# A change to a kernel

A Trainium2 kernel in Tile. Each change is traced through the code before it is run; then its result is given, and at the end why.

## The inputs

From the reference program:

~~~python
D_MODEL = 1024
BATCH = 1
SEQ = 2048
DEPTH = 1
DEC_BATCH = 8
DEC_SEQ = 8
PAST_LEN = 16384
PAGE_SIZE = 128
MIX_WIDTH = D_MODEL
SGU_WIDTH = MIX_WIDTH // 2
SGU_GROUPS = 8
SGU_GROUP_DIM = SGU_WIDTH // SGU_GROUPS
SGU_CHUNK = 128
RET_WIDTH = MIX_WIDTH - SGU_WIDTH
RET_HEADS = 4
RET_DK = RET_WIDTH // RET_HEADS
RET_DV = RET_WIDTH // RET_HEADS
RET_CHUNK = 128
ROPE_THETA = 10000.0
PLE_DIM = 256
RMS_EPS = 1e-6
LN_EPS = 1e-5
IN_WIDTH = 3 * SGU_WIDTH + RET_HEADS * (2 * RET_DK + 2 * RET_DV)
kernel_name = "hybrid_sgu_retention_decode_step"
_drawn_inputs = setup_inputs
def setup_inputs(seed: int = 0) -> dict:
    key = jax.random.key(seed)
    ks = jax.random.split(key, 16)
    f32 = jnp.float32
    nrm = lambda k, shape, s: jax.random.normal(k, shape, f32) * s
    return {
        "x_prompt": nrm(ks[0], (BATCH, SEQ, D_MODEL), 1.0),
        "x_sample": nrm(ks[1], (DEC_BATCH, DEC_SEQ, D_MODEL), 1.0),
        "state_ret": nrm(ks[2], (DEPTH, DEC_BATCH, RET_HEADS, RET_DK, RET_DV), 0.5),
        "p_prompt": nrm(ks[3], (DEPTH, BATCH, SEQ, PLE_DIM), 1.0),
        "p_sample": nrm(ks[4], (DEPTH, DEC_BATCH, DEC_SEQ, PLE_DIM), 1.0),
        "w_in": nrm(ks[5], (DEPTH, D_MODEL, IN_WIDTH), D_MODEL ** -0.5),
        "w_out": nrm(ks[6], (DEPTH, MIX_WIDTH, D_MODEL), MIX_WIDTH ** -0.5),
        "norm_pre": 1.0 + nrm(ks[7], (DEPTH, D_MODEL), 0.05),
        "norm_post": 1.0 + nrm(ks[8], (DEPTH, D_MODEL), 0.05),
        "sgu_w": nrm(ks[9], (DEPTH, SGU_GROUPS, SGU_CHUNK, SGU_CHUNK), SGU_CHUNK ** -0.5),
        "sgu_b": 1.0 + nrm(ks[10], (DEPTH, SGU_GROUPS, SGU_CHUNK), 0.1),
        "sgu_ln": 1.0 + nrm(ks[11], (DEPTH, SGU_WIDTH), 0.05),
        "ret_gn": 1.0 + nrm(ks[12], (DEPTH, RET_HEADS * RET_DV), 0.05),
        "w_ple_proj": nrm(ks[13], (DEPTH, PLE_DIM, D_MODEL), PLE_DIM ** -0.5),
        "w_ple_gate": nrm(ks[14], (DEPTH, D_MODEL, D_MODEL), D_MODEL ** -0.5),
    }
def setup_inputs(seed=0):
    import zlib
    import numpy as np
    out = dict(_drawn_inputs(seed))
    spreads = {}
    factors = {}
    for name, (base, spread) in spreads.items():
        noise = np.random.default_rng([zlib.crc32(name.encode()), seed]).standard_normal(out[name].shape)
        drawn = base * np.exp(spread * noise) if base else spread * noise
        out[name] = __import__('jax').numpy.asarray(drawn.astype(out[name].dtype))
    for name, factor in factors.items():
        out[name] = (out[name] * factor).astype(out[name].dtype)
    return out
~~~

## The kernel

This version passes the check below. Parts that the changes do not touch are left out, as marked.

~~~python
import heapq
import math
from contextlib import ExitStack
import numpy as np
import concourse.bacc as bacc
import concourse.bass as bass
import concourse.tile as tile
from concourse import bass_utils, mybir
from concourse._compat import with_exitstack
F32 = mybir.dt.float32
F32R = mybir.dt.float32r
BF16 = mybir.dt.bfloat16
# ... lines 13 to 15 left out
P = 128
D = 1024
KD = 8
NT = 16
TS = 64
SB = 8
SL = 8
PAST = 16384
HEADS = 4
DK = 128
G = 8
# ... lines 27 to 30 left out
SAMPLE = NT
GAMMA = [1.0 - 2.0 ** (-5.0 - h) for h in range(HEADS)]
PH_T = 104
PH_S = 114
PH_U = 74
PH_O = 138
LAG_L = 14
LAG_O = 30
LAG_D = 12
LAG_W = 14
WARM = 36
# ... lines 42 to 47 stand in the diff
        self.count = 0
        self.live = []
        self.seq = 0
        self.events = []
    def at(self, count, fn):
        self.seq += 1
        heapq.heappush(self.events, (count, self.seq, fn))
    def later(self, lag, fn):
        self.at(self.count + lag, fn)
    def start(self, gen, lag=0):
        self.seq += 1
        item = [self.count + lag, self.seq, gen]
        self.live.append(item)
        return item
# ... lines 62 to 79 left out
        while item in self.live:
# ... lines 81 to 85 left out
def hybrid_step(ctx: ExitStack, tc: tile.TileContext, a: dict):
    nc = tc.nc
    V, S, GP, PE, SY = nc.vector, nc.scalar, nc.gpsimd, nc.tensor, nc.sync
    const = ctx.enter_context(tc.tile_pool(name="const", bufs=1))
    ring = ctx.enter_context(tc.tile_pool(name="ring", bufs=SLOTS))
    work = ctx.enter_context(tc.tile_pool(name="work", bufs=2))
    ps_main = ctx.enter_context(tc.tile_pool(name="ps_main", bufs=4, space=bass.MemoryType.PSUM))
    ps_side = ctx.enter_context(tc.tile_pool(name="ps_side", bufs=4, space=bass.MemoryType.PSUM))
    dram = ctx.enter_context(tc.tile_pool(name="dram", bufs=1, space=bass.MemoryType.DRAM))
    uid = [0]
    def name(s):
        uid[0] += 1
        return f"{s}_{uid[0]}"
    def slot(label, shape, dt=F32):
        return ring.tile(shape, dt, tag="slot", name=name(label))
    def wtile(shape, dt=F32):
        return slot("W", shape, dt)
    def xhalves(shape, dt=F32, label="X"):
        return [slot(label, shape, dt) for _ in range(2)]
    def t2k(shape, dt=F32):
        return slot("t2", shape, dt)
    def t1k(shape, dt=F32):
        return slot("t1", shape, dt)
    def block_rows(n):
        return work.tile([P, D], F32, tag="bt", name=name("bt"), bufs=2)[0:n]
    def tiny(w):
        return work.tile([P, w], F32, tag="tiny", name=name("ti"), bufs=16)
    def zbank():
        return ps_main.tile([P, 512], F32, tag="z", name=name("z"))
# ... lines 115 to 123 stand in the diff
    factors = const.tile([P, 3], F32, name="factors")
    for i, v in enumerate((0.5, math.sqrt(GELU_A), GELU_C)):
        GP.memset(factors[:, i : i + 1], v)
    nhalf = const.tile([P, 2], F32, name="nhalf")
    GP.memset(nhalf, -0.5)
    zero = const.tile([P, P], BF16, name="zero")
    GP.memset(zero, 0.0)
    warm = const.tile([P, 1], F32, name="warm")
# ... lines 132 to 137 stand in the diff
    def store(dst, src, q=None):
        st.later(LAG_D, lambda: (q or SY).dma_start(out=dst, in_=src))
    def blocks(tile_, src, n):
        parts = src if isinstance(src, list) else [src]
        out = tile_.rearrange("p (b k r) -> p b k r", b=4, r=32)
        by_k, k = out.rearrange("p b k r -> p k b r"), 0
        for part in parts:
            nk = part.shape[1] // P
            V.transpose(out=by_k[:, k : k + nk], in_=part.rearrange("p (k b r) -> p k b r", b=4, r=32))
            k += nk
        return out
    def scatter(dst, src, n, qu=None):
        def go(q):
            (qu or SY).dma_start(
# ... lines 152 to 156 left out
        st.pe = True
        PE.matmul(out, lhsT=l, rhs=r, start=start, stop=stop, skip_group_check=again)
    def weight_pass(specs):
        table, steps = {}, []
        for spec in specs:
            cell = []
            def load(spec=spec, cell=cell):
                raw = wtile([P, 512])
                SY.dma_start(out=raw, in_=spec[2])
                cell.append(raw)
            def high(spec=spec, cell=cell):
                raw, sc = cell[0], spec[3]
                hi = wtile([P, 512], F32R)
                if sc is None:
                    S.copy(out=hi, in_=raw)
                else:
                    S.activation(out=hi, in_=raw, func=AF.Copy, scale=sc)
                cell.append(hi)
            def low(spec=spec, cell=cell):
                (raw, hi), sc = cell, spec[3]
                lo = wtile([P, 512], F32R)
                if sc is None:
                    V.tensor_tensor(out=lo, in0=raw, in1=f(hi), op=ALU.subtract)
                else:
                    V.scalar_tensor_tensor(out=lo, in0=raw, scalar=sc, in1=f(hi), op0=ALU.mult, op1=ALU.subtract)
                table[spec[0], spec[1]] = (hi, lo)
                cell.clear()
            steps.append((load, high, low))
        return table, steps
    def fill(steps, counts):
        for (load, high, low), c in zip(steps, counts):
            st.at(c - LAG_W, load)
            st.at(c, high)
            st.at(c + 3, low)
    def in_specs(groups):
        return [(g, k, a["w_in"][g, k], npre[:, k : k + 1]) for g in groups for k in range(KD)]
    def split_cols(raw, t, eng):
        out = []
        for h in range(2):
            r = raw[h]
            if t == SAMPLE:
                cat = slot("A", [P, 4, P], F32R)
                hi, lo, ops = cat[:, :, 0:TS], cat[:, :, TS:P], (cat,)
            else:
                hi, lo = ops = slot("A", [P, 4, P], F32R), slot("A", [P, 4, P], F32R)
            if len(r.shape) == 4:
                hi, lo = (o.rearrange("p k (a r) -> p a k r", r=32) for o in (hi, lo))
# ... lines 204 to 208 left out
    def load_xT(t):
        src = a["xsT"] if t == SAMPLE else a["xT"][t]
        raw = xhalves([P, 4, np_(t)])
        for h in range(2):
            SY.dma_start(out=raw[h], in_=src[:, 4 * h : 4 * h + 4, :])
        return raw
    def load_tok(t):
        src = a["xs"] if t == SAMPLE else a["x"][t]
        raw = xhalves([P, 512])
# ... lines 218 to 220 left out
    def main_mms(t, ops, table, g, ks, bank):
# ... lines 222 to 224 left out
        for i, k in enumerate(ks):
            first, last = i == 0, i == n - 1
# ... lines 227 to 234 left out
    def result_of(t, bank):
        yield 1
        if t != SAMPLE:
            return bank
        c = t2k([TS, 512])
        S.copy(out=c, in_=bank[TS:P, :])
        yield 3
        V.tensor_tensor(out=c, in0=bank[0:TS, :], in1=c, op=ALU.add)
        yield 3
        return c
    def rms_scale(out, ssq, n, scale):
        GP.tensor_scalar(out=out, in0=ssq, scalar1=scale, scalar2=RMS_EPS, op0=ALU.mult, op1=ALU.add)
        GP.tensor_tensor(out=out, in0=out, in1=nhalf[0:n, 0:1], op=ALU.pow)
    sgu = {}
    def sgu_weights():
        raw = xhalves([P, 4, P])
# ... lines 251 to 262 left out
        lnw = work.tile([P, 512], F32, tag="lc", name="lnw", bufs=1)
        SY.dma_start(out=lnw, in_=a["sgu_ln"])
        sgu["ln"] = lnw
    def sgu_weights_sample():
        raw = t2k([TS, G, TS])
        SY.dma_start(out=raw, in_=a["sguT_s"])
        yield 16
        V.tensor_tensor(out=raw, in0=raw, in1=mask_s.unsqueeze(1).broadcast_to([TS, G, TS]), op=ALU.mult)
# ... lines 271 to 274 left out
        S.activation(out=g, in_=src, func=AF.Square, scale=rsall[0:n, t, 4:5])
        yield 4
        V.scalar_tensor_tensor(out=g, in0=g, scalar=1.0, in1=src, op0=ALU.add, op1=ALU.mult)
        yield 4
        S.activation(out=g, in_=g, func=AF.Tanh, scale=rsall[0:n, t, 5:6])
        yield 4
        V.scalar_tensor_tensor(out=g, in0=g, scalar=1.0, in1=src, op0=ALU.add, op1=ALU.mult)
# ... lines 282 to 284 left out
    def s_post(t, part, bank):
        n = np_(t)
        src = yield from result_of(t, bank)
        rsh, s2 = rsall[0:n, t, 3:4], rsall[0:n, t, 2:3]
# ... lines 289 to 346 left out
    def sgu_batch(b):
        whi, wlo = sgu["w"]
        vh, vl = sbatch.pop(("v", b))
        us = [sbatch.pop(("u", 2 * b + j)) for j in range(2)]
# ... lines 351 to 375 left out
    def sgu_sample(uu):
# ... lines 377 to 388 left out
        scatter(mixT[SAMPLE][:, :, 0:4, :], blocks(t2k([TS, 512]), uu, TS), TS)
    def rms_of_x(t, tok):
        n = np_(t)
# ... lines 392 to 396 left out
        acc = tiny(1)[0:n]
        GP.tensor_tensor(out=acc, in0=acc2[:, 0:1], in1=acc2[:, 1:2], op=ALU.add)
        GP.tensor_scalar(out=acc, in0=acc, scalar1=1.0 / D, scalar2=RMS_EPS, op0=ALU.mult, op1=ALU.add)
        GP.tensor_tensor(out=r, in0=acc, in1=nhalf[0:n, 0:1], op=ALU.pow)
        GP.tensor_tensor(out=rsall[0:n, t, 3:6], in0=factors[0:n], in1=r.broadcast_to([n, 3]), op=ALU.mult)
# ... lines 402 to 412 stand in the diff
        t1, t2 = t2k([P, 4, 2, 64])[0:n], t2k([P, 4, 2, 64])[0:n]
        cosb = cs[0:n, 0:64].unsqueeze(1).broadcast_to([n, 8, 64])
        sinb = cs[0:n, 64:128].unsqueeze(1).broadcast_to([n, 8, 64])
        V.scalar_tensor_tensor(out=t1.rearrange("p x y c -> p (x y) c"), in0=v8, scalar=rs, in1=cosb, op0=ALU.mult, op1=ALU.mult)
        V.scalar_tensor_tensor(out=t2.rearrange("p x y c -> p (x y) c"), in0=v8, scalar=rs, in1=sinb, op0=ALU.mult, op1=ALU.mult)
        yield 6
        qk = t2k([P, 4, 2, 64])[0:n]
        GP.tensor_tensor(out=qk[:, :, 0, :], in0=t1[:, :, 0, :], in1=t2[:, :, 1, :], op=ALU.subtract)
        GP.tensor_tensor(out=qk[:, :, 1, :], in0=t1[:, :, 1, :], in1=t2[:, :, 0, :], op=ALU.add)
        qk = qk.rearrange("p x y c -> p x (y c)")
# ... lines 423 to 428 stand in the diff
        scatter(qkT, bt, n)
        yield max(0, base + PH_T - LAG_L - st.count)
        raw = t2k([P, n // 32, 4, 32])
        SY.dma_start(out=raw, in_=qkT.rearrange("a p k r -> p a k r"))
        yield LAG_L
# ... lines 434 to 443 stand in the diff
        g = t1k([P, 256])[0:n]
# ... lines 445 to 459 stand in the diff
            yield 0
        yield 1
        s = t1k([P, 2, n])[0:n]
        V.tensor_tensor(out=s, in0=ps, in1=msk, op=ALU.mult)
        ret["S", t] = s
    def r_norm(t, pr, ps, g):
        n = np_(t)
        smp = t == SAMPLE
# ... lines 468 to 477 left out
        GP.tensor_tensor(out=fc, in0=mv[:, :, 1], in1=epsd[smp][:, hs], op=ALU.add)
        GP.tensor_tensor(out=fc, in0=fc, in1=nhalf[0:n], op=ALU.pow)
        GP.tensor_scalar(out=fc, in0=fc, scalar1=rsall[0:n, t, 3:4], scalar2=None, op0=ALU.mult)
        yield 6
        o = t1k([P, 2, P])[0:n]
        for h in range(2):
            V.tensor_scalar(
                out=o[:, h, :], in0=ps[:, h, :], scalar1=mv[:, h, 0:1], scalar2=fc[:, h : h + 1],
                op0=ALU.subtract, op1=ALU.mult,
            )
        yield 3
        GP.tensor_tensor(out=o, in0=o, in1=g.rearrange("p (h e) -> p h e", h=2), op=ALU.mult)
        yield 4
# ... lines 491 to 496 stand in the diff
        for h in range(2):
# ... lines 498 to 503 stand in the diff
            S.copy(out=new, in_=pu)
        else:
            for h in range(2):
                V.scalar_tensor_tensor(
                    out=new[:, h, :], in0=old[:, h, :], scalar=GAMMA[2 * pr + h] ** P, in1=pu[:, h, :],
                    op0=ALU.mult, op1=ALU.add,
                )
        if t == NT - 1:
            yield 2
            for h in range(2):
                S.mul(out=new[:, h, :], in_=new[:, h, :], mul=GAMMA[2 * pr + h] ** -P)
            store(a["o_stp"][:, 2 * pr : 2 * pr + 2, :], new)
        else:
            ret["st"] = new
# ... lines 518 to 524 stand in the diff
            if t > 0:
                mm(po[:, h, :], T[:, h, :], old[:, h, :], True, False)
                yield 0
            mm(po[:, h, :], s[:, h, :], v[:, h, :], t == 0, True)
            yield 0
        yield from r_norm(t, pr, po, g)
    def r_sample_state(pr):
        ret["maskq"] = wtile([P, SB, TS])
        SY.dma_start(out=ret["maskq"], in_=a["maskq"])
        for h in range(2):
            sts, split = [], []
            for q in range(2):
                s = wtile([P, 4, P])
                SY.dma_start(out=s, in_=a["state"][2 * pr + h, q])
                yield 20
                S.mul(out=s, in_=s, mul=GAMMA[2 * pr + h] ** SL)
                sts.append(s)
                for j in range(2):
                    c = wtile([P, 2, 2, P], F32R)
                    i = s[:, 2 * j : 2 * j + 2, :]
                    S.copy(out=c[:, :, 0, :], in_=i)
                    yield 3
                    V.tensor_tensor(out=c[:, :, 1, :], in0=i, in1=f(c[:, :, 0, :]), op=ALU.subtract)
                    split.append(c)
            yield 4
            ret["sst", h] = (sts, split)
    def masked_queries(qs):
        out = []
        for q in range(2):
            z = wtile([P, 4, 2, TS], F32R)
            for i in range(2):
                GP.tensor_tensor(
                    out=z[:, :, i, :],
                    in0=f(qs[:, i, :]).unsqueeze(1).broadcast_to([P, 4, TS]),
                    in1=ret["maskq"][:, 4 * q : 4 * q + 4, :],
                    op=ALU.mult,
                )
            out.append(z)
# ... lines 563 to 568 stand in the diff
        for h in range(2):
            qs = wtile([P, 2, TS], F32R)
            S.copy(out=qs[:, 0, :], in_=T[:, h, :])
            yield 2
            V.tensor_tensor(out=qs[:, 1, :], in0=T[:, h, :], in1=f(qs[:, 0, :]), op=ALU.subtract)
            zs.append((yield from masked_queries(qs)))
        yield LAG_O
        s = ret.pop(("S", t))
        po = sbank().rearrange("p (h s e) -> p h s e", h=2, s=2)
        for h in range(2):
            split = ret["sst", h][1]
            for b in range(SB):
                z = zs[h][b // 4][:, b % 4].rearrange("p s r -> p (s r)")
                mm(po[:, h], z, split[b // 2][:, b % 2], b == 0, b == SB - 1)
# ... lines 583 to 588 left out
        S.copy(out=o, in_=po[TS:P])
        yield 3
        V.tensor_tensor(out=o, in0=po[0:TS], in1=o, op=ALU.add)
        V.tensor_tensor(out=o[:, :, 0, :], in0=o[:, :, 0, :], in1=o[:, :, 1, :], op=ALU.add)
# ... lines 593 to 595 left out
        S.copy(out=kc[0:TS], in_=k)
        S.copy(out=vc[0:TS, 0:2, :], in_=v)
        S.copy(out=vc[TS:P, 0:2, :], in_=v)
        yield 6
        V.tensor_tensor(out=kc[TS:P], in0=k, in1=f(kc[0:TS]), op=ALU.subtract)
        V.tensor_tensor(out=vc[0:TS, 2:4, :], in0=v, in1=f(vc[0:TS, 0:2, :]), op=ALU.subtract)
# ... lines 602 to 611 left out
        todo = [(h, q) for h in range(2) for q in range(2)]
# ... lines 613 to 618 left out
        for h, q in todo:
# ... lines 620 to 625 left out
            sts = ret["sst", h][0][q]
            flat = sts.rearrange("p b e -> p (b e)")
            V.tensor_tensor(out=flat, in0=pu, in1=flat, op=ALU.add)
            store(a["o_sts"][2 * pr + h, q], sts)
            yield 10
    PRODUCTS = {
        "m1": ("A11", "B11", "a"), "m5": ("S1", "T1", "c"), "u2": ("S2", "T2", "a"), "c12": ("S4", "B22", "c"),
# ... lines 633 to 638 stand in the diff
            raw = slot("wraw", [P, 512])
            SY.dma_start(out=raw, in_=src(c, 4 * r + k))
            raws[r, c, k] = raw
        def scaled(r, c, k):
            sc = scale and scale(4 * r + k)
            if sc is not None:
                S.mul(out=raws[r, c, k], in_=raws[r, c, k], mul=sc)
        def job(key, k, raw, needs=(), total=None):
            cell = []
            def high():
                hi = slot("W", [P, 512], F32R)
                S.copy(out=hi, in_=raw())
                cell.append(hi)
            def low():
                lo = slot("W", [P, 512], F32R)
# ... lines 654 to 678 left out
    def fast_fill(jobs, counts):
        for (loads, scales, total, high, low), c in zip(jobs, counts):
            for fn in loads:
                st.at(c - 8 - LAG_W, fn)
            for fn in scales:
                st.at(c - 9, fn)
            if total:
                st.at(c - 7, total)
            st.at(c, high)
            st.at(c + 4, low)
    class Fast:
        first = False
        order = ORDER
        def __init__(self, tiles, tab, source, post, begin, aside, more):
            self.tiles, self.tab, self.source, self.post_, self.begin_ = tiles, tab, source, post, begin
            self.aside, self.more = aside, more
            self.sample = tiles[0] == SAMPLE
            self.raw, self.ops = {}, {}
            self.length = (32 if self.sample else 84) + sum(len(c) for c in aside)
        def load(self):
            for i, h in ((0, 0), (0, 1)) if self.sample else ((0, 0), (1, 0), (1, 1), (0, 1)):
                t = self.tiles[i]
                raw = slot("X", [P, np_(t) // 32, 4, 32])
                SY.dma_start(out=raw, in_=self.source[t].rearrange("a p k r -> p a k r")[:, :, 4 * h : 4 * h + 4, :])
                self.raw[i, h] = raw
        def split(self, key, raw):
            if self.sample:
                cat = slot("A", [P, 4, P], F32R)
# ... lines 707 to 713 stand in the diff
            self.ops[key] = ops
        def total(self, x, y, op):
            out = slot("sum", [P, 4, 4, 32])
            GP.tensor_tensor(out=out, in0=x, in1=y, op=op)
            return out
        def prep(self):
            r = self.raw
            if self.sample:
                yield from self.split("A11", r[0, 0])
                yield 8
                yield from self.split("A12", r[0, 1])
                yield from self.more(self.tiles)
                return
            tot = {}
            sums = {
                "S1": lambda: self.total(r[1, 0], r[1, 1], ALU.add),
                "S2": lambda: self.total(tot["S1"], r[0, 0], ALU.subtract),
                "S4": lambda: self.total(r[0, 1], tot["S2"], ALU.subtract),
                "S3": lambda: self.total(r[0, 0], r[1, 0], ALU.subtract),
            }
            raw = {"A11": r[0, 0], "A22": r[1, 1], "A12": r[0, 1]}
            keys = [PRODUCTS[p][0] for p in self.order]
            todo = [x for x in keys if x in sums]
            for i, x in enumerate(keys):
                if todo:
                    y = todo.pop(0)
                    tot[y] = sums[y]()
                yield from self.split(x, tot[x] if x in tot else raw[x])
                yield 8
            yield from self.more(self.tiles)
        def begin(self):
# ... lines 745 to 752 left out
        def main_pair(self):
            banks, seq, fresh = {}, [], set()
            for i, p in enumerate(self.order):
# ... lines 756 to 758 left out
                for k in range(4):
                    for j in range(3):
                        def go(x=x, y=y, b=b, k=k, j=j, new=new):
# ... lines 762 to 765 left out
                            hi, lo = self.ops[x]
                            wh, wl = self.tab[y, k]
                            mm(banks[b], (hi, hi, lo)[j][:, k, :], (wh, wl, wh)[j], start and new, stop, not new)
                        seq.append((go, None))
# ... lines 770 to 773 left out
        def after(self, p, banks):
            t0, t1 = self.tiles
            c = self.parts = getattr(self, "parts", {})
            yield 1
            def copy(key, b):
                c[key] = slot("C", [P, 512])
                S.copy(out=c[key], in_=banks[b])
# ... lines 781 to 786 stand in the diff
                copy("m5", "c")
            elif p == "u2":
                copy("u2", "a")
            elif p == "c12":
                add("u2", "c", t0, 1)
# ... lines 792 to 801 stand in the diff
            def after(i):
                yield 1
                if i in (1,):
                    return
                b = banks[(0, None, 1, 0)[i]]
                o = slot("C", [TS, 512])
                S.copy(out=o, in_=b[TS:P, :])
                yield 3
                V.tensor_tensor(out=o, in0=b[0:TS, :], in1=o, op=ALU.add)
                if i == 0:
                    c["m1"] = o
                    return
                yield 3
                if i == 2:
                    V.tensor_tensor(out=o, in0=o, in1=c["m1"], op=ALU.add)
                    yield 3
                yield from self.post_(SAMPLE, 1 if i == 2 else 0, o)
            for i, (x, y, b) in enumerate(plan):
                for k in range(4):
                    for j in range(2):
                        def go(i=i, x=x, y=y, b=b, k=k, j=j):
                            self.need(x)
                            first, last = i < 2 and k == 0 and j == 0, k == 3 and j == 1
                            if first:
                                banks[b] = zbank()
                            mm(banks[b], self.ops[x][0][:, k, :], self.tab[y, k][j], first, last, i >= 2)
                        seq.append((go, None))
                seq[-1] = (seq[-1][0], lambda i=i: st.start(after(i)))
# ... lines 830 to 835 stand in the diff
        n = np_(t)
        if part == 0:
            c1["acc", t] = tiny(2)[0:n]
        acc = c1["acc", t]
        c1[part, t] = src
        junk = t2k([P, 512])[0:n]
        S.activation(out=junk, in_=src, func=AF.Square, accum_out=acc[:, part : part + 1])
        if part == 0:
# ... lines 844 to 846 left out
        GP.tensor_tensor(out=r, in0=acc[:, 0:1], in1=acc[:, 1:2], op=ALU.add)
# ... lines 848 to 862 left out
    def c2_begin(tiles):
        def load():
            for t in tiles:
                for g in (1, 0):
                    tl = slot("x2", [P, 512])[0 : np_(t)]
                    SY.dma_start(out=tl, in_=x2d[t][:, 512 * g : 512 * g + 512])
                    c2["x2", t, g] = tl
        st.later(40 if 15 in tiles else 68, load)
    def c2_operands(tiles):
        raws = []
# ... lines 873 to 877 left out
        for t, raw in zip(tiles, raws):
            z = slot("A", [P, 2, 2, P], F32R)
            if t == SAMPLE:
                hi, lo, ops = z[:, 0, :, 0:TS], z[:, 0, :, TS:P], (z[:, 0],)
            else:
                hi, lo = ops = z[:, 0], z[:, 1]
# ... lines 884 to 890 left out
        S.activation(out=th, in_=th, func=AF.Tanh, scale=0.5)
# ... lines 892 to 906 left out
    def ple_products(t, g):
        seq, bank = [], [None]
        for k in range(2):
            for j in range(2 if t == SAMPLE else 3):
                def go(k=k, j=j):
                    ops = c2["p", t]
# ... lines 913 to 920 left out
    class Unit:
        def __init__(self, kind, tiles, tables, pr=None):
            self.kind, self.tiles, self.tab, self.pr = kind, tiles, tables, pr
            self.raw, self.ops = {}, {}
            self.first = False
            full = tiles[0] != SAMPLE
            self.length = {"S": 72 if full else 48, "R": 48 if full else 32, "C": 48 if full else 32}[kind] * len(tiles)
        def load(self):
            for t in self.tiles:
                if self.kind == "C":
                    self.raw[t] = xhalves([P, np_(t) // 32, 4, 32])
                    for h in range(2):
                        src = mixT[t].rearrange("a p k r -> p a k r")[:, :, 4 * h : 4 * h + 4, :]
                        SY.dma_start(out=self.raw[t][h], in_=src)
# ... lines 935 to 943 stand in the diff
                    self.raw["tok", t] = load_tok(t)
        def prep(self):
            for t in self.tiles:
                self.ops[t] = yield from split_cols(self.raw.pop(t), t, GP if self.kind == "S" else V)
                if self.kind == "S":
                    yield 2
                    yield from rms_of_x(t, self.raw["tok", t])
                    if t == SAMPLE:
                        st.start(sgu_weights_sample())
        def begin(self):
            if self.kind == "C":
                t = self.tiles[0]
                def load():
                    c1["tok", t] = load_tok(t)
                st.later(20, load)
        def main(self):
            kind, seq = self.kind, []
            def group(t, ops, g, ks, post, new_bank=zbank):
                bank = [None]
                mms = main_mms(t, ops, self.tab, g, ks, bank)
                first = mms[0]
                def begin():
# ... lines 966 to 984 left out
            elif kind == "C":
                t = self.tiles[0]
                for g in range(2):
                    seq += group(t, opsof(t), g, range(KD), lambda b, g=g: c1_post(t, g, b))
            else:
                t, pr = self.tiles[0], self.pr
                seq += group(t, opsof(t), 3 + 2 * pr, range(KD), lambda b: r_qk(t, pr, b))
                seq += group(t, opsof(t), 4 + 2 * pr, range(KD), lambda b: r_vg(t, pr, b))
            return seq
    class _Lazy:
        def __init__(self, d, k):
            self.d, self.k = d, k
        def __getitem__(self, i):
            return self.d[self.k] if i == 0 else None
    order = list(range(8)) + [SAMPLE] + list(range(8, NT))
    pairs = [[2 * j, 2 * j + 1] for j in range(NT // 2)]
    tabS, fillS = weight_pass(in_specs([1, 0, 2]))
# ... lines 1002 to 1019 stand in the diff
        if tiles[0] == SAMPLE:
            before = [(SAMPLE, 1), (SAMPLE, 0)]
        else:
            t0, t1 = tiles
            before = [(t0, 1), (t1, 1), (t1, 0), (t0, 0)]
        if j == 8:
# ... lines 1026 to 1032 stand in the diff
        c += u.length
    with tc.manual_schedule(engines={ENG.PE, ENG.SP, ENG.Activation, ENG.DVE, ENG.Pool}):
        idle = sbank()
        for _ in range(WARM):
            PE.matmul(idle[:, 0:P], lhsT=zero, rhs=zero, start=True, stop=True)
        u0 = units[0]
        for t in u0.tiles:
            u0.ops[t] = [(slot("A", [P, 4, P], F32R), slot("A", [P, 4, P], F32R)) for _ in range(2)]
        def x_part(t, q):
            s = slice(2 * q, 2 * q + 2)
            raw = t1k([P, 2, P])
            SY.dma_start(out=raw, in_=a["xT"][t, :, s, :])
            hi, lo = u0.ops[t][q // 2]
# ... lines 1046 to 1048 left out
        for q in range(4):
            for j in range(2):
                load, high, low = fillS[2 * q + j]
# ... lines 1052 to 1057 left out
            x_part(u0.tiles[2], q)
# ... lines 1059 to 1061 left out
        for j in range(16):
            st.at(F_A * j + F_0, fillS[8 + j][0])
            st.at(F_A * j + F_B + F_0, fillS[8 + j][1])
            st.at(F_A * j + F_B + F_0 + 3, fillS[8 + j][2])
        for j in range(3):
            st.at(24 + 14 * j, lambda j=j: first_rms(j))
        st.at(66, sgu_norm)
        for j, key in enumerate(list(specs)[1:]):
# ... lines 1070 to 1098 stand in the diff
            elif i == 2:
                lead = begin[u] - 202, begin[u] - begin[units[1]]
            else:
                lead = begin[u] - begin[units[i - 2]], begin[u] - begin[units[i - 1]]
            st.at(begin[u] - lead[0], u.load)
            st.at(begin[u] - lead[1], lambda u=u: start_prep(u))
        for i, u in enumerate(units):
            assert st.count == begin[u]
            if isinstance(u, Unit) and i:
                st.finish(u.prepping)
            u.begin()
# ... lines 1110 to 1115 left out
def host_layout(x_prompt, x_sample, state_ret, p_prompt, p_sample, w_in, w_out, norm_pre, norm_post,
                sgu_w, sgu_b, sgu_ln, ret_gn, w_ple_proj, w_ple_gate):
    c = np.ascontiguousarray
    A = lambda v: np.asarray(v)
    x = A(x_prompt)[0].reshape(NT, P, D)
    xs = A(x_sample).reshape(TS, D)
    arr = {}
    arr["x"] = c(x)
    arr["xs"] = c(xs)
    arr["xT"] = c(x.reshape(NT, P, KD, P).transpose(0, 3, 2, 1))
    arr["xsT"] = c(xs.reshape(TS, KD, P).transpose(2, 1, 0))
    w = A(w_in)[0]
    groups = [w[:, 0:512], w[:, 512:1024], w[:, 1024:1536]]
    for pr in range(2):
        q0, k0, v0, g0 = (1536 + 512 * i + 256 * pr for i in range(4))
        groups.append(np.concatenate([w[:, q0 : q0 + 256], w[:, k0 : k0 + 256]], axis=1))
        groups.append(np.concatenate([w[:, v0 : v0 + 256], w[:, g0 : g0 + 256]], axis=1))
    arr["w_in"] = c(np.stack([g.reshape(KD, P, 512) for g in groups]))
    cols2 = lambda m: c(A(m)[0].reshape(-1, P, 2, 512).transpose(2, 0, 1, 3))
# ... lines 1135 to 1141 stand in the diff
    sb = A(sgu_b)[0]
    arr["sbias"] = c(sb.T)
    arr["sbias_s"] = c(np.tile(sb[:, :SL].T, (SB, 1)))
    s0 = A(state_ret)[0]
    arr["state"] = c(s0.reshape(2, 4, HEADS, DK, DK).transpose(2, 0, 3, 1, 4))
    arr["pT"] = c(A(p_prompt)[0, 0].reshape(NT, P, 2, P).transpose(0, 3, 2, 1))
    arr["psT"] = c(A(p_sample)[0].reshape(TS, 2, P).transpose(2, 1, 0))
    return arr
def constants():
    arr = {}
    ex = -np.arange(64, dtype=np.float32) / np.float32(64)
    inv = (10000.0 ** ex.astype(np.float64)).astype(np.float32)
    cs = np.zeros((NT + 1, P, P), np.float32)
# ... lines 1155 to 1161 left out
    tril = (j[:, None] <= j[None, :]).astype(np.float32)
# ... lines 1163 to 1165 left out
    same = s[:, None] // SL == s[None, :] // SL
# ... lines 1167 to 1169 left out
    cols = np.zeros((P, 16), np.float64)
# ... lines 1171 to 1203 left out
~~~

## The check

Each version is built for the chip and then run in the instruction-level simulator with its race detector on. The run must end, and the outputs must be finite and agree with the reference within bounds. A version can fail by a data race, a semaphore race, a deadlock, NaN or inf, wrong values, a read of memory that it has not written, or a refusal by the build. The simulator fills memory that was never written with NaN and refuses most reads of bytes that still belong to an earlier tile. Tile gives a tile its slot at its first write; tiles of one tag take their slots in the order in which the code first writes them, while other ready work may be reordered; a deadlock over slots is found when the kernel is built.

## Change 1, to the kernel above

~~~diff
--- before.py
+++ after.py
@@ -42,6 +42,7 @@
 F_A = 7
 F_B = 20
 F_0 = 10
+F_U = 22
 SLOTS = 101
 class Stream:
     def __init__(self):
@@ -115,9 +116,9 @@
     def sbank():
         return ps_side.tile([P, 512], F32, tag="s", name=name("s"))
     f = lambda ap: ap.bitcast(F32)
-    specs = dict(npre=[P, KD], mask=[P, HEADS, P], tril=[P, P], cols=[P, 16], sbias=[P, G], sbias_s=[TS, G], mask_s=[TS, TS], maskb=[P, SB])
+    specs = dict(npre=[P, KD], mask=[P, HEADS, P], tril=[P, P], cols=[P, 16], sbias=[P, G], retgn=[P, 4], sbias_s=[TS, G], mask_s=[TS, TS], maskb=[P, SB])
     cst = {k: const.tile(s, F32, name="c_" + k) for k, s in specs.items()}
-    npre, mask, tril, cols, sbias, sbias_s, mask_s, maskb = (cst[k] for k in specs)
+    npre, mask, tril, cols, sbias, retgn, sbias_s, mask_s, maskb = (cst[k] for k in specs)
     wk = {False: cols[:, 0:4], True: cols[0:TS, 4:8]}
     epsd = {False: cols[:, 8:12], True: cols[0:TS, 12:16]}
     rsall = const.tile([P, NT + 1, 6], F32, name="rsall")
@@ -132,6 +133,9 @@
     S.activation(out=warm, in_=nhalf[:, 0:1], func=AF.Tanh)
     mixT = [dram.tile([4 if t < NT else 2, P, KD, 32], F32, name=f"mixT{t}") for t in range(NT + 1)]
     x2T = [dram.tile([4 if t < NT else 2, P, KD, 32], F32, name=f"x2T{t}") for t in range(NT + 1)]
+    xsum = [
+        {k: [dram.tile([P, 4, P], F32, name=f"x{k}{j}{i}") for i in "hl"] for k in ("S1", "S2", "S3", "S4")} for j in range(NT // 2)
+    ]
     x2d = [dram.tile([P if t < NT else TS, D], F32, name=f"x2d{t}") for t in range(NT + 1)]
     st = Stream()
     np_ = lambda t: TS if t == SAMPLE else P
@@ -402,11 +406,11 @@
         GP.tensor_scalar(out=rsall[0:n, t, 1:2], in0=acc, scalar1=4.0 * LN_EPS, scalar2=None, op0=ALU.mult)
         GP.tensor_tensor(out=rsall[0:n, t, 2:3], in0=rsall[0:n, t, 3:4], in1=rsall[0:n, t, 3:4], op=ALU.mult)
     ret = {}
-    def r_qk(t, pr, bank):
+    def r_qk(t, pr, bank, done=False):
         base = st.count - 24
         n = np_(t)
         smp = t == SAMPLE
-        src = (yield from result_of(t, bank))[0:n]
+        src = (bank if done else (yield from result_of(t, bank)))[0:n]
         rs = rsall[0:n, t, 0:1]
         cs = ret.pop(("cs", t))
         v8 = src.rearrange("p (x c) -> p x c", c=64)
@@ -423,6 +427,7 @@
         w = wk[smp][:, 2 * pr : 2 * pr + 2].unsqueeze(2).broadcast_to([n, 2, P])
         GP.tensor_tensor(out=qk[:, 2:4, :], in0=qk[:, 2:4, :], in1=w, op=ALU.mult)
         ret["k", t] = qk
+        ret["at", t] = st.count
         yield 10
         bt = blocks(t2k([P, 512])[0:n], qk.rearrange("p x c -> p (x c)"), n)
         qkT = dram.tile([n // 32, P, 4, 32], F32, tag=f"qkT{n}", name=name("qkT"), bufs=4)
@@ -434,10 +439,10 @@
         T = t2k([P, 4, n])
         S.copy(out=T.rearrange("p k (a r) -> p a k r", r=32), in_=raw)
         ret["T", t] = (T, st.count + 3)
-    def r_vg(t, pr, bank):
+    def r_vg(t, pr, bank, done=False):
         n = np_(t)
         base = st.count - 48
-        src = (yield from result_of(t, bank))[0:n]
+        src = (bank if done else (yield from result_of(t, bank)))[0:n]
         rs, rsh = rsall[0:n, t, 0:1], rsall[0:n, t, 3:4]
         v = t1k([P, 2, P])[0:n]
         S.activation(out=v.rearrange("p h e -> p (h e)"), in_=src[:, 0:256], func=AF.Copy, scale=rs)
@@ -445,15 +450,16 @@
         S.activation(out=g, in_=src[:, 256:512], func=AF.Tanh, scale=rsh)
         yield 4
         V.scalar_tensor_tensor(out=g, in0=g, scalar=1.0, in1=src[:, 256:512], op0=ALU.add, op1=ALU.mult)
-        yield 2
-        GP.tensor_tensor(out=g, in0=g, in1=ret["gn"][0:n, 256 * pr : 256 * pr + 256], op=ALU.mult)
         yield max(0, base + PH_U - st.count)
+        while ("k", t) not in ret or st.count < ret["at", t] + F_U:
+            yield 2
         yield from (r_sample if t == SAMPLE else r_tile)(t, pr, v, g)
     def r_scores(t, msk):
         n = np_(t)
         while ("T", t) not in ret or st.count < ret["T", t][1]:
             yield 2
         T = ret["T", t][0]
+        ret["scored"] = st.count
         ps = sbank()[0:n, 0 : 2 * n].rearrange("p (h c) -> p h c", h=2)
         for h in range(2):
             mm(ps[:, h, :], T[:, 2 + h, :], T[:, h, :], True, True)
@@ -491,6 +497,8 @@
         bt = blocks(t1k([P, 256])[0:n], o.rearrange("p h e -> p (h e)"), n)
         scatter(mixT[t][:, :, 4 + 2 * pr : 6 + 2 * pr, :], bt, n)
     def r_tile(t, pr, v, g):
+        while ret.get(("turn", pr), 0) != t:
+            yield 2
         base = st.count - PH_U
         qk = ret.pop(("k", t))
         pu = sbank()[:, 0:256].rearrange("p (h e) -> p h e", h=2)
@@ -498,6 +506,7 @@
             mm(pu[:, h, :], qk[:, 2 + h, :], v[:, h, :], True, True)
             yield 0
         yield 1
+        ret["turn", pr] = t + 1
         old = ret.pop("st", None)
         new = t1k([P, 2, P])
         if t == 0:
@@ -518,7 +527,7 @@
         yield max(0, base + PH_S - st.count)
         yield from r_scores(t, mask[:, 2 * pr : 2 * pr + 2, :])
         T = ret.pop(("T", t))[0]
-        yield max(0, base + PH_O - st.count)
+        yield max(0, max(base + PH_O, ret["scored"] + 22) - st.count)
         s = ret.pop(("S", t))
         po = sbank()[:, 0:256].rearrange("p (h e) -> p h e", h=2)
         for h in range(2):
@@ -563,6 +572,7 @@
             yield 4
         return out
     def r_sample(t, pr, v, g):
+        yield max(0, ret["sample", pr] - st.count)
         yield from r_scores(t, mask_s.unsqueeze(1).broadcast_to([TS, 2, TS]))
         T, qk = ret.pop(("T", t))[0], ret.pop(("k", t))
         zs = []
@@ -633,6 +643,7 @@
         "u3": ("S3", "T3", "a"), "c21": ("A22", "T4", "d"), "c11": ("A12", "B21", "b"),
     }
     ORDER = ("m1", "m5", "u2", "c12", "u3", "c21", "c11")
+    RETENTION = ("m1", "m5", "c11", "u2", "c12", "c21", "u3")
     def fast_weights(src, scale=None):
         table, raws, jobs = {}, {}, []
         def load(r, c, k):
@@ -707,7 +718,8 @@
                 hi, lo, ops = cat[:, :, 0:TS], cat[:, :, TS:P], (cat,)
             else:
                 hi, lo = ops = slot("A", [P, 4, P], F32R), slot("A", [P, 4, P], F32R)
-            hi, lo = (o.rearrange("p k (a r) -> p a k r", r=32) for o in (hi, lo))
+            if raw.shape[1] != 4 or len(raw.shape) == 4:
+                hi, lo = (o.rearrange("p k (a r) -> p a k r", r=32) for o in (hi, lo))
             S.copy(out=hi, in_=raw)
             yield 4
             V.tensor_tensor(out=lo, in0=raw, in1=f(hi), op=ALU.subtract)
@@ -781,6 +793,7 @@
             def add(key, b, t, part):
                 V.tensor_tensor(out=c[key], in0=banks[b], in1=c[key], op=ALU.add)
                 st.start(self.post_(t, part, c[key]), 1)
+            late = self.order.index("c21") < self.order.index("u3")
             if p == "m1":
                 copy("m1", "a")
             elif p == "m5":
@@ -792,10 +805,12 @@
             elif p == "u3":
                 copy("u3", "a")
                 add("m5", "a", t1, 1)
-            elif p == "c21":
+                if late:
+                    add("u3", "d", t1, 0)
+            elif p == "c11":
+                add("m1", "b", t0, 0)
+            elif not late:
                 add("u3", "d", t1, 0)
-            else:
-                add("m1", "b", t0, 0)
         def main_sample(self):
             banks, seq, c = {}, [], {}
             plan = (("A11", "B11", 0), ("A11", "T1", 1), ("A12", "B22", 1), ("A12", "B21", 0))
@@ -830,6 +845,72 @@
                 if i < len(self.aside):
                     seq += self.aside[i]
             return seq
+    def spill_sums(j):
+        t0, t1 = 2 * j, 2 * j + 1
+        r0, r1 = load_xT(t0), load_xT(t1)
+        yield 20
+        s2 = slot("sum", [P, 4, P])
+        todo = [
+            ("S1", r1[1], lambda: GP.tensor_tensor(out=r1[1], in0=r1[0], in1=r1[1], op=ALU.add)),
+            ("S2", s2, lambda: GP.tensor_tensor(out=s2, in0=r1[1], in1=r0[0], op=ALU.subtract)),
+            ("S4", r0[1], lambda: GP.tensor_tensor(out=r0[1], in0=r0[1], in1=s2, op=ALU.subtract)),
+            ("S3", r0[0], lambda: GP.tensor_tensor(out=r0[0], in0=r0[0], in1=r1[0], op=ALU.subtract)),
+        ]
+        for key, raw, total in todo:
+            total()
+            yield 10
+            hi, lo = slot("A", [P, 4, P], F32R), slot("A", [P, 4, P], F32R)
+            S.copy(out=hi, in_=raw)
+            yield 6
+            V.tensor_tensor(out=lo, in0=raw, in1=f(hi), op=ALU.subtract)
+            for o, d in zip((hi, lo), xsum[j][key]):
+                store(d, f(o))
+            yield 20
+    class FastR(Fast):
+        def __init__(self, tiles, tab, pr, order):
+            self.pr, self.order = pr, order
+            Fast.__init__(self, tiles, tab, None, self.finished, None, [], None)
+        def finished(self, t, part, src):
+            return (r_vg, r_qk)[part](t, self.pr, src, True)
+        def load(self):
+            for t in self.tiles:
+                cs = work.tile([P, P], F32, tag="cs", name=name("cs"), bufs=5)
+                SY.dma_start(out=cs[0 : np_(t)], in_=a["cs"][t, 0 : np_(t)])
+                ret["cs", t] = cs
+        def prep(self):
+            if self.sample:
+                raw = load_xT(SAMPLE)
+                yield 24
+                for h in range(2):
+                    yield from self.split(("A11", "A12")[h], raw[h])
+                    yield 4
+                return
+            raws = {}
+            half = {"A11": (0, 0), "A12": (0, 1), "A22": (1, 1)}
+            keys = [PRODUCTS[p][0] for p in self.order]
+            def fetch(x):
+                if x in half:
+                    i, h = half[x]
+                    raws[x] = slot("X", [P, 4, P])
+                    SY.dma_start(out=raws[x], in_=a["xT"][self.tiles[i]][:, 4 * h : 4 * h + 4, :])
+                else:
+                    ops = slot("A", [P, 4, P], F32R), slot("A", [P, 4, P], F32R)
+                    for o, d in zip(ops, xsum[self.tiles[0] // 2][x]):
+                        SY.dma_start(out=f(o), in_=d)
+                    self.ops[x] = ops
+            fetch(keys[0])
+            yield 12
+            fetch(keys[1])
+            yield 6
+            for i, x in enumerate(keys):
+                if i + 2 < len(keys):
+                    fetch(keys[i + 2])
+                yield 4
+                if x in half:
+                    yield from self.split(x, raws[x])
+                    yield 4
+                else:
+                    yield 8
     c1 = {}
     def c1_post(t, part, bank):
         src = (yield from result_of(t, bank))[0 : np_(t)]
@@ -935,9 +1016,7 @@
                     continue
                 self.raw[t] = load_xT(t)
                 if self.kind == "R":
-                    if t == SAMPLE:
-                        st.start(r_sample_state(self.pr))
-                    cs = work.tile([P, P], F32, tag="cs", name=name("cs"), bufs=3)
+                    cs = work.tile([P, P], F32, tag="cs", name=name("cs"), bufs=5)
                     SY.dma_start(out=cs[0 : np_(t)], in_=a["cs"][t, 0 : np_(t)])
                     ret["cs", t] = cs
                 else:
@@ -1002,18 +1081,16 @@
     class Remap:
         def __getitem__(self, gk):
             return tabS[[1, 0, 2][gk[0]], gk[1]]
-    tabR, stepsR = [], []
-    for pr in range(2):
-        tb, fl = weight_pass(in_specs([3 + 2 * pr, 4 + 2 * pr]))
-        tabR.append(tb)
-        stepsR.append(fl)
-    tabC1, stepsC1 = weight_pass([(g, k, a["w_out"][g, k], None) for g in range(2) for k in range(KD)])
+    tabR0, stepsR0 = weight_pass(in_specs([3, 4]))
+    tabR1, jobsR1 = fast_weights(lambda c, k: a["w_in"][6 - c, k], lambda k: npre[:, k : k + 1])
+    tabC1, stepsC1 = weight_pass([(g, k, a["w_out"][g, k], retgn[:, k - 4 : k - 3] if k > 3 else None) for g in range(2) for k in range(KD)])
     tabC2, jobsC2 = fast_weights(lambda c, k: a["w_gate"][c, k])
     tabP, stepsP = weight_pass([(g, k, a["w_ple"][g, k], None) for g in range(2) for k in range(2)])
     unitsS = [Unit("S", [0, 1, 2], Remap())] + [Unit("S", [t], Remap()) for t in order[3:]]
     unitsS[0].first = True
-    unitsR = [[Unit("R", [t], tabR[pr], pr) for t in order] for pr in range(2)]
-    unitsC1 = [Unit("C", [t], tabC1) for t in order]
+    unitsR0 = [Unit("R", [t], tabR0, 0) for t in order]
+    unitsR1 = [FastR(p, tabR1, 1, RETENTION if j else ORDER) for j, p in enumerate(pairs)] + [FastR([SAMPLE], tabR1, 1, ORDER)]
+    unitsC1 = [Unit("C", [t], tabC1) for t in list(range(NT)) + [SAMPLE]]
     unitsC2, before = [], []
     for j, tiles in enumerate(pairs[:4] + [[SAMPLE]] + pairs[4:]):
         aside = [ple_products(*tg) for tg in before]
@@ -1026,7 +1103,7 @@
             own = [ple_products(*tg) for tg in before]
             aside = (aside + [[]] * 4)[0:4] + [own[0], own[1] + own[2] + own[3]]
         unitsC2.append(Fast(tiles, tabC2, x2T, c2_post, c2_begin, aside, c2_operands))
-    units = unitsS + unitsR[0] + unitsR[1] + unitsC1 + unitsC2
+    units = unitsS + unitsR0 + unitsR1 + unitsC1 + unitsC2
     begin, c = {}, 0
     for u in units:
         begin[u] = c
@@ -1070,29 +1147,32 @@
             st.at(90 + 5 * j, lambda key=key: SY.dma_start(out=cst[key], in_=a[key]))
         st.start(sgu_weights(), 150)
         first8 = lambda u2: [begin[u2] + 12 * j for j in range(8)]
-        fill(stepsR[0], [begin[unitsS[-1]] + 8 + 4 * j for j in range(8)] + [begin[unitsS[-1]] + 40 + 5 * j for j in range(8)])
-        us = unitsR[0]
-        fill(stepsR[1], first8(us[-3]) + [begin[us[-1]] + 6 + 6 * j for j in range(8)])
-        us = unitsR[1]
-        fill(stepsC1, first8(us[-3]) + [begin[us[-1]] + 6 + 6 * j for j in range(8)])
+        fill(stepsR0, [begin[unitsS[-1]] + 8 + 4 * j for j in range(8)] + [begin[unitsS[-1]] + 40 + 5 * j for j in range(8)])
+        for j in range(NT // 2):
+            st.start(spill_sums(j), 350 + 190 * j)
+        last = begin[unitsR0[-1]]
+        fast_fill(jobsR1, [last - 22 * (14 - j) for j in range(14)] + [last + 8 + 8 * j for j in range(14)])
+        last = begin[unitsR1[-2]]
+        fill(stepsC1, [last + 50 + 5 * j for j in range(16)])
+        for pr, u in ((0, unitsR0[8]), (1, unitsC1[4])):
+            ret["sample", pr] = begin[u] + (PH_U if pr == 0 else 0)
+            st.start(r_sample_state(pr), begin[u] - 96)
         last = begin[unitsC1[-1]]
         fast_fill(jobsC2, [last - 20 * (18 - j) for j in range(18)] + [last + 8 + 9 * j for j in range(10)])
         fill(stepsP, [last + 90 + 10 * j for j in range(4)])
-        def ret_gn():
-            ret["gn"] = work.tile([P, 512], F32, tag="lc", name="gnw", bufs=1)
-            SY.dma_start(out=ret["gn"], in_=a["ret_gn"])
         def c1_norm():
             ret["npost"] = xhalves([P, 512], label="npost")
             for h in range(2):
                 SY.dma_start(out=ret["npost"][h], in_=a["npost"][:, 512 * h : 512 * h + 512])
-        st.at(begin[unitsR[0][0]], ret_gn)
         st.at(begin[unitsC1[0]] + 20, c1_norm)
         def start_prep(u):
             u.prepping = st.start(u.prep())
         for i, u in enumerate(units):
             if i == 0:
                 continue
-            if isinstance(u, Fast):
+            if isinstance(u, FastR):
+                lead = 48, 46
+            elif isinstance(u, Fast):
                 lead = 92, 54
             elif i == 1:
                 lead = begin[u] - 118, begin[u] - 136
@@ -1135,7 +1215,8 @@
     arr["w_out"], arr["w_gate"], arr["w_ple"] = cols2(w_out), cols2(w_ple_gate), cols2(w_ple_proj)
     arr["npre"] = c(A(norm_pre)[0].reshape(KD, P).T)
     rep = lambda v: c(np.tile(A(v)[0][None], (P, 1)))
-    arr["npost"], arr["sgu_ln"], arr["ret_gn"] = rep(norm_post), rep(sgu_ln), rep(ret_gn)
+    arr["npost"], arr["sgu_ln"] = rep(norm_post), rep(sgu_ln)
+    arr["retgn"] = c(A(ret_gn)[0].reshape(HEADS, P).T)
     sw = A(sgu_w)[0]
     arr["sguT"] = c(sw.transpose(2, 0, 1))
     arr["sguT_s"] = c(np.tile(sw[:, :SL, :SL].transpose(2, 0, 1), (SB, 1, SB)))
~~~

### Trace

1. The diff, in order.
 - `F_U = 22` is a new wait.
 - Constant `retgn=[P, 4]` replaces the `gn` multiply and its `lc` load.
 - `xsum` adds DRAM tiles `[P, 4, P]`, hi and lo, for 8 pairs.
 - `r_qk` and `r_vg` gain `done`. `ret["at", t]`, `ret["scored"]`, `ret["turn", pr]` and `ret["sample", pr]` are new keys.
 - `RETENTION` reorders the products. `Fast.split` takes 3-D raws, and `after` gains `late`.
 - `spill_sums` and `FastR` are new and use tag `slot`. `cs` goes from 3 to 5 bufs.
 - Unit lists and fill counts change, and SAMPLE moves last in R1 and C1.
 - The host writes `retgn`.

2. Folding `gn`. The removed line multiplied `g` along the columns of `pr`. Now `retgn[:, k - 4 : k - 3] if k > 3` scales the rows of `w_out`. Row 512 + 128(k-4) + p matches `reshape(HEADS, P).T`, and `mixT` chunks 4 to 7 hold the retention half. Head 2·pr + h maps to chunk 4 + 2·pr + h. `weight_pass` applies `sc` in both `high` and `low`. `list(specs)[1:]` loads `retgn` near count 110, long before C1. The algebra agrees.

3. The sums. `r1[1]` becomes A21 + A22 = S1; `s2` = S1 − A11; `r0[1]` = A12 − S2 = S4; `r0[0]` = A11 − A21 = S3. Is A11 overwritten before S2 reads it? S2's total is the second in `todo` and S3's is the last. These formulas equal those in `Fast.prep`, whose `r[1, 0]` is t1's lower half.

4. Are the spilled tiles written before they are read? `spill_sums(7)` starts at 350 + 1330 = 1680. It takes about 20 + 4·36 = 164, plus 12 for the store: about 1856. S units take 16·72 + 48 = 1200 and R0 takes 16·48 + 32 = 800, so R1 begins at 2000 and the first prep at 1954. All stores are issued before that, and Tile tracks the DRAM tile between store and load.

5. Is the load legal? `SY.dma_start(out=f(o), in_=d)` is F32 to F32. The Trainium skill says casting belongs to GpSimd DMAs and that a float32r destination always casts; the bitcast avoids it. The bits were rounded by `S.copy` or the vector subtract into F32R. Whether the builder demands that a matmul's F32R operand come straight from a rounding instruction is not stated in any printed line. This stays a residual risk.

6. `split` shapes. C2 raws have four dims and are rearranged as before. FastR full raws are `[P, 4, P]` and sample raws `[P, 4, 64]`, three dims with `shape[1] == 4`, so no rearrange. `hi` is `[P, 4, P]` or `cat[:, :, 0:TS]`. Shapes agree.

7. `after` under RETENTION. m1: copy a. m5: copy c. c11: `add("m1", "b", t0, 0)`. u2: copy a, holding m1 + u2. c12: bank c plus u2, t0 part 1. c21 at index 5: no branch fires, because `late` is true. u3 at index 6: copy a, a + m5, then d + u3. Bank a receives m1, u2, u3 in that order either way. Does adding into `c["m1"]` early spoil u2? u2 reads bank a, not the copy. Under ORDER, c21 falls to `elif not late` as before. Two z banks serve a and c, and two s banks serve b and d; each pool has bufs 4.

8. Column mapping. `6 - c` gives part 0 = group 6 (v, g) and part 1 = group 5 (q, k); `(r_vg, r_qk)[part]` matches. In `main_sample`, i == 2 is part 1, likewise.

9. r_vg for t0 now starts before r_qk. `while ("k", t) not in ret or ...` holds it. A stale key from pr 0? `ret.pop(("k", t))` in `r_tile` removes it, as does `r_sample`. `("T", t)` is popped too. The state is taken in turn: `ret["turn", pr] = t + 1` is set, then `old` is popped and `ret["st"] = new` follows with no printed yield before it. At t = 15 of pr 0, `st` is not refilled, so pr 1 starts from None, and its t = 0 writes by copy.

10. `cs` bufs. Pair j loads two at begin − 48, when pair j−1 may still hold two: four of five. At the R0 boundary at most t = 15 and pair 0: three.

11. Weight counts. `jobsR1` has 14 + 14 = 28 = 7·4 jobs. Job 27 is at last + 112, its low at 116; product 6, k = 3 is used near last + 48 + 81 = 129. Job 14 at last + 8 precedes last + 90. Pair 0 uses ORDER, presumably the job order; lines 654 to 678 are left out.
 C1 fills run last + 50 to 125, low 128; group 1's last k is used at last + 116 + 24 + 21 = 161.
 C2 now begins at last + 32, because SAMPLE ends C1. Job 27's low at 93 precedes 113. `stepsP` ends at 123, and the first aside falls at 32 + 84 + 12 = 128. Tight, and met.

12. Sample order. pr 1 states start at `begin[C1[4]] − 96` and take about 112, ready at +16. `r_sample` starts at +0 and reaches `ret["sst", h]` after two query splits and `LAG_O`, beyond +50. C1 SAMPLE loads at `begin[C1[14]]`, 480 counts later, so `mixT[SAMPLE]` is written by then. C2's SAMPLE is unit 4, 336 counts after C2 begins, so `x2T[SAMPLE]` is there at its load.

13. Slots. C1 weights need 32 while R1 weights hold 56. From last + 48 pair 7 frees T2, by 72 T4, by 84 T3: 24 slots, leaving 32 for the sample. At last + 84 about 14 C1 slots exist. Operands, X, C and retention tiles add perhaps 30, below 101. The full total cannot be formed. `cs` adds 1024 bytes and `retgn` a few; the space total cannot be formed.

14. Names inherited by `FastR`. `begin` is not overridden and `begin_` is None; `Fast.begin` is in left-out lines 745 to 752, so whether None is guarded is not printed. `more` is used only in the overridden `prep`. `S.mul(..., mul=sc)` now receives a `[P, 1]` operand; the Trainium skill allows a per-partition scale on ScalarE, but the builder's wrapper is not shown.

15. Weighing. No printed line gives a fault. The arithmetic, key lifetimes and fill counts close. The riskiest new access is the read of `xsum` into F32R slots, closed for order by the 1856 against 1954 counts. The remaining doubt is a build refusal (step 5 or 14), then a slot deadlock. The forecast is a pass.

Verdict before the run: it passes the check (chance of passing: 70 in 100).

### Result

The version passed the check. It also gave the right result on a Trainium2 chip.

## Why change 1 passed

A near version deadlocked:

~~~text
DeadlockException: Deadlock detected!
Tile cs_1222_5804 (needed by I-5805, InstDMACopy from kernel.py::878) is waiting for a slot of tag 'cs' of pool 'work' (bufs=3); all of that tag's slots are held by cs_1145_5517, cs_1146_5519, cs_1221_5802.
If the tiles on a line above must be live at the same time, raise bufs= for their tag or give some of them another tag.
  line 1273, in kernel: with tile.TileContext(nc) as tc:
~~~

From that version to this one:

~~~diff
--- before.py
+++ after.py
@@ -875,5 +875,5 @@
         def load(self):
             for t in self.tiles:
-                cs = work.tile([P, P], F32, tag="cs", name=name("cs"), bufs=3)
+                cs = work.tile([P, P], F32, tag="cs", name=name("cs"), bufs=5)
                 SY.dma_start(out=cs[0 : np_(t)], in_=a["cs"][t, 0 : np_(t)])
                 ret["cs", t] = cs
@@ -1017,5 +1017,5 @@
                 self.raw[t] = load_xT(t)
                 if self.kind == "R":
-                    cs = work.tile([P, P], F32, tag="cs", name=name("cs"), bufs=3)
+                    cs = work.tile([P, P], F32, tag="cs", name=name("cs"), bufs=5)
                     SY.dma_start(out=cs[0 : np_(t)], in_=a["cs"][t, 0 : np_(t)])
                     ret["cs", t] = cs
~~~

The easiest place to break is `FastR.load`. It allocates one `cs` tile for each of two tiles, 48 counts before the unit begins (`lead = 48, 46`). A full unit lasts 84 counts, so pair j+1 loads at count 36 of pair j. By then neither `cs` of pair j is released. A `cs` is read in `r_qk`, which starts at c12 or u3; in `RETENTION` these end at counts 60 and 84. Four `cs` tiles are therefore live together, and `bufs=5` gives each its own slot.

With `bufs=3` the near version stopped at build. `cs_1145` and `cs_1146` are one pair, `cs_1221` is the next pair's first tile, and `cs_1222` found no slot. The message names the write at kernel.py::878, which is the DMA in `FastR.load`. That wait sits in the SP order under `manual_schedule`. Likely the cycle closes through tag `slot`: later SP loads, such as the next pair's first fetch two counts on, write tiles of that tag before the ones that `r_qk` writes when it reads the old `cs`, and tiles of one tag are first written in code order; the message does not name that link.

The earlier kernel kept `bufs=3` safely because each R unit held one tile and so one `cs`. The deciding rule, that a tag's live tiles may not exceed its slots, comes from the message. Four slots were not run.

The trace in hindsight. The forecast was right. Step 10 decided it: two held plus two loaded, "four of five". Two numbers are false. Step 4 says "about 1856" for the last store: 1680 + 20 + 3·36 + 16 + 12 = 1836, since the closing `yield 20` follows the store; the margin grows. Step 12 says "336 counts after C2 begins": units 1 to 3 each carry 24 aside matmuls, so 84 + 3·108 = 408.

The result settles the doubts in steps 5 and 14: the builder accepted `xsum` loaded into F32R slots, `begin_` as None, and `S.mul` with a `[P, 1]` operand. It also settles the uncounted slots in step 13. Step 11's job order and step 14's `begin` rested on left-out lines.

To carry over. When a unit starts to process two tiles at a time and prefetches for the next unit, count the tiles of each tag live at the prefetch, taking releases from the product order, and compare with `bufs`.
